# A change to a kernel

A Trainium2 kernel in Tile. Each change is traced through the code before it is run; then its result is given, and at the end why.

## The inputs

From the reference program:

~~~python
D_MODEL = 2048
BATCH = 1
SEQ = 256
DEPTH = 1
CONV_WIDTH = D_MODEL // 2
DW_CONV_SIZE = 31
SG_WIDTH = D_MODEL // 2
SG_CHUNK = 128
SG_GROUPS = 8
SG_GROUP_DIM = SG_WIDTH // SG_GROUPS
N_HEADS = D_MODEL // 128
N_KV_GROUPS = 4
HEADS_PER_GROUP = N_HEADS // N_KV_GROUPS
HEAD_DIM = D_MODEL // 32
CMP_BLOCK = 32
CMP_STRIDE = 16
CMP_HIDDEN = 4 * HEAD_DIM
SLC_BLOCK = 64
SLC_TOP_N = 16
WINDOW = 512
NSA_Q_BLOCK = 64
D_FF = 5632
FFN_CONV_SIZE = 3
A_IN = 2 * CONV_WIDTH
B_IN = 2 * SG_WIDTH
Q_IN = N_HEADS * HEAD_DIM
KV_IN = 6 * N_KV_GROUPS * HEAD_DIM
NSA_GATE_IN = 3 * N_HEADS
MERGE_IN = 3 * D_MODEL
N_IN = A_IN + B_IN + Q_IN + KV_IN + NSA_GATE_IN + MERGE_IN
EPS = 1e-6
NEG = -1e30
FORCE = 1e4
kernel_name = "hybrid_conformer_gmlp_nsa_block"
~~~

The reference program's inputs, by name, type and shape:

~~~text
x: float32 [1, 256, 2048]
norm_mix_pre: float32 [1, 2048]
norm_mix_post: float32 [1, 2048]
norm_ffn_pre: float32 [1, 2048]
norm_ffn_post: float32 [1, 2048]
w_in: float32 [1, 2048, 12848]
conv_a_w: float32 [1, 31, 1024]
conv_a_b: float32 [1, 1024]
ln_a_g: float32 [1, 1024]
ln_a_b: float32 [1, 1024]
w_a_out: float32 [1, 1024, 2048]
ln_b_g: float32 [1, 1024]
ln_b_b: float32 [1, 1024]
sg_w: float32 [1, 8, 128, 128]
sg_b: float32 [1, 8, 128]
w_b_out: float32 [1, 1024, 2048]
cmp_pe_k: float32 [1, 32, 64]
cmp_w1_k: float32 [1, 32, 64, 256]
cmp_w2_k: float32 [1, 256, 64]
cmp_pe_v: float32 [1, 32, 64]
cmp_w1_v: float32 [1, 32, 64, 256]
cmp_w2_v: float32 [1, 256, 64]
w_c_out: float32 [1, 1024, 2048]
w_o: float32 [1, 2048, 2048]
w_up: float32 [1, 2048, 11264]
ffn_conv_w: float32 [1, 3, 11264]
ffn_conv_b: float32 [1, 11264]
w_down: float32 [1, 5632, 2048]
~~~

## The kernel

This version passes the check below. Parts that the changes do not touch are left out, as marked.

~~~python
from collections import deque
from contextlib import ExitStack
import concourse.bass as bass
import concourse.tile as tile
from concourse import mybir
from concourse._compat import with_exitstack
F32 = mybir.dt.float32
R = mybir.dt.float32r
AF = mybir.ActivationFunctionType
ALU = mybir.AluOpType
AX = mybir.AxisListType
PSUM = bass.MemoryType.PSUM
D = 2048
T = 256
KT = 16
FF = 5632
NFT = FF // 128
EPS = 1e-6
EARLY = [(0, 1), (2, 3), (4, 5), (6, 7), (8, 9), (11, 12), (13, 14), (15, 16), (17, 18), (19, 20)]
LATE = [(22, 23), (24, 25), (26, 27)]
PLAIN = [*range(28, 33), 10, 21, *range(33, NFT)]
PAIRS = EARLY + LATE
FIRST = "PPPYPLYPQPLYPQPYPLYPQPYPQPYPQPYPPP"
SECOND = "PPPRRRRWYWPWYWPYGYPYPYPYPYKPYKYKYPKBPYYKK"
MADE = [(p, j) for p, steps in enumerate((FIRST, SECOND)) for j, c in enumerate(c for c in steps if c in "QY") if c == "Y"]
BA, BB, BC, BG = 2100, 2200, 2200, 2500
PR = 1000
WARM = [512] * 12 + [128] * 2
S1, S2, S3 = 6, 12, 14
TINY = 1e-30
NEG = -1e30
C_NMP, C_NFP, C_CW, C_CB, C_LG, C_LB, C_PK, C_PV, C_FW, C_FB = 0, 16, 32, 280, 288, 296, 304, 320, 336, 600
N_FP = 688
K_MK, K_CA, K_C1, K_BM, K_KM, K_RJ, K_ID, K_END = 0, 256, 288, 320, 448, 512, 516, 644
@with_exitstack
def block(ctx: ExitStack, tc: tile.TileContext, x, xf, fp, cst, rows, sgw, w1, w2, wf_a, wt_bv, wf_bu, wf_c,
          wt_vs, wf_q, wt_g, wt_p, wt_o, wf_up, wt_dn, wt_dq, out):
    nc = tc.nc
    V, S, PE, G = nc.vector, nc.scalar, nc.tensor, nc.gpsimd
    PZ = ctx.enter_context(tc.tile_pool(name="pz", bufs=1))
    P0 = ctx.enter_context(tc.tile_pool(name="p0", bufs=1))
    PH_ctx = ExitStack()
    PH = PH_ctx.enter_context(tc.tile_pool(name="ph", bufs=1, side="right"))
    PS = ctx.enter_context(tc.tile_pool(name="ps", bufs=4, space=PSUM))
    marks = set()
    PB = {}
    def banks(single, double):
        if PB:
            PB["ctx"].close()
        PB["ctx"] = ctx.enter_context(ExitStack())
        PB["pool"] = PB["ctx"].enter_context(tc.tile_pool(name=f"pb{single}{len(marks)}", bufs=single, space=PSUM))
        PB["double"] = double
    def bank(shape, name):
        return PB["pool"].tile(shape, F32, tag="bg", name=name)
    def two_banks(shape, name):
        return PB["pool"].tile(shape, F32, tag="bg2", bufs=PB["double"], name=name)
    def row(i0, n):
        return bass.AP(tensor=rows.tensor, offset=rows.offset + i0, ap=[[0, 128], [1, n]])
    bg = deque()
    debt = [0.0]
    def pump(ns):
        debt[0] = min(debt[0], 0.0) + ns if not bg else debt[0] + ns
        while bg and debt[0] > 0:
            try:
                debt[0] -= next(bg[0])
            except StopIteration:
                bg.popleft()
    uid = [0]
    behind = []
    def fetch(src, n):
        uid[0] += 1
        raw = P0.tile([128, 1024], F32, tag="wraw", bufs=5, name=f"wraw{uid[0]}")
        fetched[0] = nc.sync.dma_start(raw[:, :n], src).ins
        return raw
    fetched = [None]
    def rests(name):
        return P0.tile([128, 1152], R, tag="wlo", bufs=4, name=name)
    def spread(k):
        return k % 8 * 128 + (0, 16, 20)[(k > 0) + (k == KT - 1)]
    def split2(raw):
        hi = P0.tile([128, 1024], R, tag="whi", bufs=4, name="s" + raw.name)
        lo = rests("r" + raw.name)[:, 0:1024]
        for c in (slice(0, 512), slice(512, 1024)):
            with chained():
                a = S.activation(hi[:, c], raw[:, c], AF.Copy)
                v = V.tensor_sub(lo[:, c], raw[:, c], hi[:, c].bitcast(F32))
            chain[:] = [a.ins, v.ins]
        return hi, lo
    chain = []
    def chained():
        order = ExitStack()
        for ins in chain:
            order.enter_context(tc.issue_after(ins))
        return order
    def piece(src, n, into=None, first=None):
# ... lines 96 to 99 left out
        else:
            hi = P0.tile([128, 1024], R, tag="whi", bufs=4, name=f"whi{uid[0]}")
            lo = rests(f"wlo{uid[0]}")
        with ExitStack() as order:
            if behind:
# ... lines 105 to 108 left out
            S.activation(hi[:, :n], raw[:, :n], AF.Copy)
            if first is None:
                V.tensor_sub(lo[:, :n], raw[:, :n], hi[:, :n].bitcast(F32))
            else:
                apart(lo, raw, hi, first)
        return hi, lo
    def apart(lo, raw, hi, first, do=None):
        for a, b, to in ((0, 128, 0), (128, 1024, 144)) if first else ((0, 896, 16), (896, 1024, 916)):
            x = (lo[:, to:to + b - a], raw[:, a:b], hi[:, a:b].bitcast(F32))
            if do:
                do(V, V.tensor_sub, *x)
            else:
                V.tensor_sub(*x)
    def granule(src, feat=False):
        return [piece(src[:, a:a + 1024], 1024, first=not a if feat else None) for a in (0, 1024)]
    def ftile(src, mov):
        hs = granule(src, True)
        ps = PS.tile([128, 2, T], F32, tag="acc", name=f"ps{uid[0]}")
        mm_f(ps, hs, mov)
        return ps
    def mm_f(ps, ws, mov):
        for run in lumps(ps, ws, mov):
            run()
    def lumps(ps, ws, mov, t=None):
        ts = slice(0, T) if t is None else slice(t * 128, t * 128 + 128)
        n = 8 * len(ws)
        m = 8 if n > 8 else 7
        def h(ks):
            for k in ks:
                c = (k % 8) * 128
                ins = PE.matmul(ps[:, :, ts], lhsT=ws[k // 8][0][:, c:c + 128], rhs=mov[:, k, :, ts],
                                start=(k == 0 and not t), stop=(k == n - 1), skip_group_check=t is not None).ins
            return ins
        def l(ks):
            for k in ks:
                c = spread(k)
                ins = PE.matmul(ps[:, 1, ts], lhsT=ws[k // 8][1][:, c:c + 128], rhs=mov[:, k, 0, ts], start=False,
                                stop=False, skip_group_check=True).ins
            return ins
        return [lambda: h(range(m)), lambda: l(range(n)), lambda: h(range(m, n))]
    pe_last = [None]
    def in_line(work, *args):
        with tc.issue_after(pe_last[0]):
            pe_last[0] = work(*args)
    def mm_t(ps, xh, xl, hi, lo, first, last):
        PE.matmul(ps, lhsT=xh, rhs=hi, start=first, stop=False)
        PE.matmul(ps, lhsT=xh, rhs=lo, start=False, stop=False)
        return PE.matmul(ps, lhsT=xl, rhs=hi, start=False, stop=last).ins
    def until(name):
        while name not in marks:
            try:
                debt[0] -= next(bg[0])
            except StopIteration:
                bg.popleft()
    def mark(name):
        marks.add(name)
        yield 0
    T1 = {}
    def fsum(ps, dst, scale=1.0, rb=None):
        t1 = T1["pool"].tile([128, T], F32, tag="q", bufs=T1["bufs"], name=f"t1_{uid[0]}")
        with tc.high_priority(offset=int(PR)):
            S.activation(t1, ps[:, 1], AF.Copy)
            V.tensor_add(t1 if rb is not None else dst, ps[:, 0], t1)
            if rb is not None:
                V.scalar_tensor_tensor(dst, t1, scale, rb, op0=ALU.mult, op1=ALU.mult)
    act_last = [None]
    def rsqrt(pool, var, n, nm):
        if n == T:
            y, t = q1("rsy" + nm), q1("rst" + nm)
        else:
            y = pool.tile([128, n], F32, tag=f"rs_y{n}", bufs=2, name="rsy" + nm)
            t = pool.tile([128, n], F32, tag=f"rs_t{n}", bufs=2, name="rst" + nm)
        act_last[0] = S.activation(y, var, AF.Sqrt).ins
        V.reciprocal(y, y)
        V.tensor_mul(t, y, y)
        V.scalar_tensor_tensor(t, t, -0.5, var, op0=ALU.mult, op1=ALU.mult)
        V.scalar_tensor_tensor(y, t, 1.5, y, op0=ALU.add, op1=ALU.mult)
        return y
    fps = PZ.tile([128, N_FP], F32, name="fps")
    idn = PH.tile([128, 128], F32, name="idn")
    P1c = ExitStack()
    P1 = P1c.enter_context(tc.tile_pool(name="p1", bufs=1))
    T1["pool"], T1["bufs"] = P1, 12
    def q1(name, shape=(128, T)):
        return P1.tile(list(shape), F32, tag="q", bufs=12, name=name)
    def s16(pool, shape, dt, name):
        return pool.tile(shape, dt, tag="s16", bufs=1 if pool is P0 else 3, name=name)
    def s8(shape, dt, name):
        return P1.tile(shape, dt, tag="s8", bufs=4, name=name)
    xt = s16(P1, [128, KT, T], F32, "xt")
    raws = []
    def xin(a, b, queue=nc.sync):
        with ExitStack() as after:
            if a >= 4:
                after.enter_context(tc.issue_after(fetched[0]))
            fetched[0] = queue.dma_start(xt[:, a:b], xf[:, a:b]).ins
    xin(0, 1, S)
    S.dma_start(fps[:, 0:C_CW], fp[:, 0:C_CW])
    xin(1, 2, S)
    raws.append(fetch(wt_bv[0, :, 0:512], 512))
    nc.sync.dma_start(raws[0][:, 512:], wt_bv[0, :, 512:])
    raws.append(fetch(wt_bv[1], 1024))
    for k in range(2, 5):
        if k % 2 == 0:
            xin(k, k + 2)
        raws.append(fetch(wt_bv[k], 1024))
    warm = PZ.tile([128, 1], F32, name="warm")
    G.memset(warm, 1.0)
    S.activation(warm, warm, AF.Sqrt)
    ident = idn
    banks(4, 0)
    wz = P1.tile([128, 512], mybir.dt.bfloat16, tag="q", bufs=12, name="wz")
    G.memset(wz, 1.0)
    wp0 = PS.tile([128, 512], F32, tag="acc", name="warm0")
    for n in WARM:
        PE.matmul(wp0[:, 0:n], lhsT=wz[:, 0:128], rhs=wz[:, 0:n], start=True, stop=True)
    cs = P1.tile([128, K_END - 128], F32, name="cs")
    ones = P1.tile([128, 128], F32, name="ones")
    G.memset(ones, 1.0 / 1024)
    def diag(r, nm):
        dg = q1(f"dg{nm}", (128, 128)) if nm[0] == "h" else small(f"dg{nm}", (128, 128))
        return dg, V.tensor_scalar(dg, ident, r, None, op0=ALU.mult).ins
    def norm1(parts, nm, n=1):
        v = PZ.tile([128, n], F32, tag=f"ssv{n}", bufs=4, name="ssv" + nm)
        V.reduce_sum(v, parts, axis=AX.X)
        variance[0] = V.tensor_scalar(v, v, 1.0 / D, EPS, op0=ALU.mult, op1=ALU.add).ins
        return rsqrt(PZ, v, n, nm)
    variance = [None]
    junk = P0.tile([128, 512], mybir.dt.bfloat16, name="junk")
    hT = PH.tile([128, KT, 2, T], R, tag="hT", name="hT")
    PH.tile([128, 120], F32, name="fill")
    def enter(k):
        w = fps[:, C_NMP + k:C_NMP + k + 1]
        with chained():
            a = S.activation(hT[:, k, 0], xt[:, k], AF.Copy, scale=w)
            v = V.scalar_tensor_tensor(hT[:, k, 1], xt[:, k], w, hT[:, k, 0].bitcast(F32), op0=ALU.mult,
                                       op1=ALU.subtract)
        chain[:] = [a.ins, v.ins]
    sq = s8([128, 4, T], F32, "sq")
    def square(k):
        i = k % 3 + 1 if k else 0
        with chained():
            a = S.activation(sq[:, i], xt[:, k], AF.Square)
            if k:
                v = V.tensor_add(sq[:, 0], sq[:, 0], sq[:, i])
                chain[:] = [a.ins, v.ins]
    hbr = s16(P0, [128, 16 * T], F32, "hb")
    hb = hbr[:, 0:2304].rearrange("p (j c) -> p j c", j=8)
    rb = hbr[:, 2304:2560]
    rh = P1.tile([128, 2], F32, name="rh")
    cv = s16(P1, [128, 2, 8, T], F32, "cv")
    ca = cv[:, 0]
    vb = cv[:, 1].rearrange("p a b -> p (a b)").rearrange("p (t c) -> p t c", t=2)
    rsg = s8([128, 2, 8, 128], F32, "rsg")
    rgb = s8([128, 2, 1024], F32, "rgb")
    def tables(i):
        if i == 0:
            nc.sync.dma_start(fps[:, C_CW:], fp[:, C_CW:])
            G.tensor_scalar(fps[:, C_CW:C_CB], fps[:, C_CW:C_CB], 0.5, None, op0=ALU.mult)
        elif i == 1:
            nc.sync.dma_start(cs, cst[:, 0:K_END - 128])
        elif i == 2:
            nc.sync.dma_start(rgb.rearrange("p a n -> p (a n)"), row(4096, 2048))
        elif i == 4:
            nc.sync.dma_start(rsg[:, 0], sgw)
            for g in range(8):
                G.affine_select(rsg[:, 0, g], rsg[:, 0, g], pattern=[[1, 128]], compare_op=ALU.is_ge, fill=0.0,
                                base=0, channel_multiplier=-1)
        elif i == 5:
            nc.sync.dma_start(rsg[:, 1].rearrange("p g t -> p (g t)"), row(6144, 1024))
    def rms_sum():
        ssp = bank([128, 2], "ssp")
        for t in range(2):
            in_line(lambda: PE.matmul(ssp[:, t:t + 1], lhsT=sq[:, 0, t * 128:t * 128 + 128], rhs=ones[:, 0:1],
                                      start=True, stop=True).ins)
        with tc.high_priority(offset=int(PR)):
            v = PZ.tile([128, 2], F32, tag="ssv2", bufs=4, name="ssvx")
            V.tensor_scalar(v, ssp, 1024.0 / D, EPS, op0=ALU.mult, op1=ALU.add)
            r0 = rsqrt(PZ, v, 2, "x")
            V.tensor_scalar(rh, r0, 0.5, None, op0=ALU.mult)
            return r0, [diag(r0[:, t:t + 1], f"h{t}")[0] for t in range(2)]
    def rms_all(dgs):
        rbp = bank([128, T], "rbp")
        for t in range(2):
            in_line(lambda: PE.matmul(rbp[:, t * 128:t * 128 + 128], lhsT=ones, rhs=dgs[t], start=True, stop=True).ins)
        with tc.high_priority(offset=int(PR)):
            S.activation(rb, rbp, AF.Copy, scale=1024.0)
# ... lines 296 to 299 left out
    pv = {(cb, t): PS.tile([128, 512], F32, tag="acc", name=f"pv{cb}_{t}") for cb in range(2) for t in range(2)}
    tss = [slice(t * 128, t * 128 + 128) for t in range(2)]
    for k in range(KT):
        for j, cb in ((k, 0), (k, 1)) if k < 14 else ((14, 0), (15, 0)) if k == 15 else ():
            hi, lo = parts[j]
            c = slice(cb * 512, cb * 512 + 512)
            if k:
                for t in range(2):
                    ops = (pv[cb, t], hT[:, j, 0, tss[t]], hT[:, j, 1, tss[t]], hi[:, c], lo[:, c], False, j == KT - 1)
                    if k < 13:
                        mm_t(*ops)
# ... lines 311 to 315 left out
            for x_i, w_i in ((0, hi), (1, hi), (0, lo)):
                for t in range(2):
                    PE.matmul(pv[cb, t], lhsT=hT[:, k, x_i, tss[t]], rhs=w_i[:, c], start=(x_i == 0 and w_i is hi),
                              stop=False)
        if k == 13:
            r0, dgs = rms_sum()
        n = k + 2
        if n < KT:
            if n >= 5:
                if n in (6, 8, 10):
# ... lines 326 to 334 left out
        if k >= 4:
            for i in range((k - 3) * 16 // 9 - 1 if k > 4 else 0, (k - 2) * 16 // 9 - 1 if k < 12 else KT):
                if k < 13:
                    square(i)
        if k == 13:
            chain.clear()
    def gelus(cb):
        for t in range(2):
            with tc.high_priority(offset=int(PR)):
                S.activation(vb[:, t, cb * 512:cb * 512 + 512], pv[cb, t], AF.Gelu, scale=r0[:, t:t + 1])
    gelus(0)
    for j in (14, 15):
# ... lines 347 to 349 left out
        for t in range(2):
            in_line(mm_t, pv[1, t], hT[:, j, 0, tss[t]], hT[:, j, 1, tss[t]], hi[:, 512:], lo[:, 512:], False, j == 15)
    gelus(1)
    def lnb_gen():
        mv = P1.tile([128, 2, 2], F32, name="mv")
        st = P1.tile([128, 2, 2, 6], F32, name="bst")
# ... lines 356 to 360 left out
        var = P1.tile([128, 2], F32, name="bvar")
# ... lines 362 to 378 left out
    def conv_gen(i):
        js = (2 * i, 2 * i + 1)
        def w(j, k):
            return fps[:, C_CW + j * 31 + k:C_CW + j * 31 + k + 1]
        for j in js:
            S.activation(ca[:, j], hb[:, j, 30:286], AF.Identity, bias=fps[:, C_CB + j:C_CB + j + 1],
                         scale=w(j, 30))
        for k in range(30):
            for j in js:
                V.scalar_tensor_tensor(ca[:, j], hb[:, j, k:k + T], w(j, k), ca[:, j], op0=ALU.mult,
                                       op1=ALU.add)
                yield 400
    def lna_gen():
        def total(acc, nm):
            ps = bank([128, T], "lnp" + nm)
            PE.matmul(ps, lhsT=ones, rhs=acc, start=True, stop=True)
            return ps
# ... lines 396 to 419 left out
        for j in range(8):
            z = q1(f"lz{j}")
            g = q1(f"lg{j}")
            V.tensor_mul(ca[:, j], ca[:, j], r)
            S.activation(z, ca[:, j], AF.Identity, bias=fps[:, C_LB + j:C_LB + j + 1],
                         scale=fps[:, C_LG + j:C_LG + j + 1])
            S.activation(g, z, AF.Tanh, scale=0.5)
            V.scalar_tensor_tensor(z, g, 1.0, z, op0=ALU.add, op1=ALU.mult)
# ... lines 428 to 431 left out
    BUDGET = BA
    for j in range(8):
        pa = ftile(wf_a[2 * j], hT)
        sa = q1(f"sa{j}")
        fsum(pa, sa, rb=rb)
        pump(BUDGET)
        pg = ftile(wf_a[2 * j + 1], hT)
        tg = q1(f"tg{j}")
        fsum(pg, tg, rb=rb)
# ... lines 441 to 447 left out
    BUDGET = BB
# ... lines 449 to 464 left out
    for j in range(8):
        pu = ftile(wf_bu[j], hT)
        uu = q1(f"uu{j}")
        fsum(pu, uu, rb=rb)
# ... lines 469 to 475 left out
    BUDGET = BC
    kcv = s8([128, 2, 2, T], F32, "kcv")
    for i in range(4):
        pc = ftile(wf_c[i], hT)
        fsum(pc, kcv[:, i // 2, i % 2], rb=rb)
        pump(BUDGET)
    kcb = P1.tile([128, 2, 32], F32, name="kcb")
    vbd = P1.tile([128, 2, 4, 128], F32, name="vbd")
# ... lines 484 to 490 left out
    def cmp_prep(kv):
        bk = s8([128, 16, 2, 64], R, f"bk{kv}")
        bk_box[kv] = bk
        pe = fps[:, (C_PK, C_PV)[kv]:(C_PK, C_PV)[kv] + 16]
        for c in range(4):
            tmp = q1(f"bt{kv}{c}", (128, 4, 4, 16))
# ... lines 497 to 506 left out
    def cmp_gen(kv):
# ... lines 508 to 528 left out
        hid = P1.tile([128, 2, 64], F32, tag="hid", bufs=2, name=f"hid{kv}")
        for h in range(2):
            th = P1.tile([128, 64], F32, tag="hth", bufs=2, name=f"hth{kv}{h}")
# ... lines 532 to 556 left out
    sel = P1.tile([128, 64], F32, name="sel")
# ... lines 558 to 564 left out
    for i in range(4):
        pc = ftile(wf_c[4 + i], hT)
        fsum(pc, kk[:, i % 2, i // 2], rb=rb)
        pump(BUDGET)
    vsw = kkv[:, 1].rearrange("p (t c) -> p t c", t=2)
    gsg = P1.tile([128, 2, 48], F32, name="gsg")
    pvs = [[PS.tile([128, 304 if b == 0 else 256], F32, tag="acc", name=f"pvs{t}{b}") for b in range(2)]
           for t in range(2)]
    for b, (w, each, a0) in enumerate(((304, 3, 0), (256, 4, KT * 304))):
        for k0 in range(0, KT, each):
            ks = range(k0, min(k0 + each, KT))
            hi, lo = piece(wt_vs[:, a0 + k0 * w:a0 + (ks[-1] + 1) * w], len(ks) * w)
            for i, k in enumerate(ks):
                c = slice(i * w, i * w + w)
                for t in range(2):
                    ts = slice(t * 128, t * 128 + 128)
                    mm_t(pvs[t][b], hT[:, k, 0, ts], hT[:, k, 1, ts], hi[:, c], lo[:, c], k == 0, k == KT - 1)
            pump(BUDGET * len(ks) * w / 2240)
        for t in range(2):
            with tc.high_priority(offset=int(PR)):
# ... lines 585 to 588 left out
    V.tensor_scalar(gsgf, gsgf, 1.0, 0.5, op0=ALU.add, op1=ALU.mult)
    qf = s8([128, 8, T], F32, "qf")
    for i in range(8):
        pq = ftile(wf_q[i], hT)
        fsum(pq, qf[:, i], scale=0.125, rb=rb)
        pump(BUDGET)
    Ct_box = {}
    def cmp_attn(qt):
# ... lines 597 to 603 left out
        m = P1.tile([128, 16], F32, tag="cm", name=f"cm{qt}")
        def bc(a):
            return a[:, None, :].to_broadcast([128, 16, 16])
        def bi(a):
            return a[:, :, None].to_broadcast([128, 16, 16])
        V.tensor_add(e, psf, bc(cs[:, K_CA + qt * 16:K_CA + qt * 16 + 16]))
        V.reduce_max(m, e, axis=AX.X)
        yield 800
        V.tensor_sub(e, e, bi(m))
        S.activation(e, e, AF.Exp)
        V.tensor_mul(e, e, bc(cs[:, K_C1 + qt * 16:K_C1 + qt * 16 + 16]))
        yield 800
        V.reduce_sum(m, e, axis=AX.X)
        V.tensor_scalar(m, m, TINY, None, op0=ALU.max)
        V.reciprocal(m, m)
        m4 = m.rearrange("p (g j r) -> p g j r", g=2, j=4)
        V.tensor_mul(m4, m4, gsg[:, qt, 0:16].rearrange("p (g r j) -> p g j r", g=2, r=2))
        V.tensor_mul(e, e, bi(m))
        yield 1300
        pp = bank([128, 2, 128], f"pcp{qt}")
# ... lines 624 to 629 left out
    def in_turns(work):
        last = None
        for out, lhsT, rhs, start, stop in work:
            with ExitStack() as order:
                if last is not None:
                    order.enter_context(tc.issue_after(last))
                last = PE.matmul(out, lhsT=lhsT, rhs=rhs, start=start, stop=stop, skip_group_check=True).ins
    half = [slice(0, 64), slice(64, 128)]
    class Unit:
        def __init__(self, qt, gg, br):
            self.at = qt, gg, br
            self.nm = f"{qt}{gg}{br}"
        def scores(self):
# ... lines 643 to 649 left out
            m = self.m = P1.tile([128, 2, 8], F32, tag="am", bufs=2, name="am" + self.nm)
# ... lines 651 to 707 left out
    def attn():
        units = [Unit(qt, gg, br) for qt in range(2) for gg in range(2) for br in range(2)]
        yield from units[0].scores()
        for n, u in enumerate(units):
            if n + 1 < len(units):
                yield from units[n + 1].scores()
            yield from u.weights()
            if u.at[2] == 0:
                O = bank([128, 4, 128], "O" + u.nm)
            yield from u.values(O)
    for qt in range(2):
        bg.append(cmp_attn(qt))
    def alloc_C():
        Ct_box["t"] = s16(P1, [128, 8, 2, T], R, "Ct")
        Ct_box["ep"] = s16(P1, [128, 2, 2, 4, T], F32, "ep")
        banks(2, 1)
        yield 0
    def single():
        banks(4, 0)
        yield 0
    bg.append(alloc_C())
    bg.append(attn())
    bg.append(single())
    bg.append(mark("C"))
    BUDGET = BG
    mac = s16(P0, [128, 2, D], F32, "mac")
    mix = {}
    made = tc.dram_tile([max(len(MADE), 1), 128, 2560], F32, name="made")
    def weight_sums(quads, room):
        for n in quads:
            p, j = MADE[n]
            y = room(n)
            L, U = slice(0, 512), slice(512, 1024)
            b, a, t = y[:, 0:1024], y[:, 1024:2048], y[:, 2048:2560]
            for x in (b, a):
                V.tensor_copy(x[:, 0:1], now[0][:, 0:2].bitcast(F32)[:, 0:1] if now[0] is junk else now[0][:, 0:1].bitcast(F32))
            G.dma_start(b, wt_dq[p, j][:, 0:1024])
            G.dma_start(a, wt_dq[p, j][:, 1024:])
            yield
            yield
            V.tensor_sub(t, b[:, L], a[:, U])
            G.dma_start(made[n, :, 1024:1536], t)
            yield
            V.tensor_sub(a[:, U], a[:, U], a[:, L])
            G.dma_start(made[n, :, 0:1024], a)
            yield
            V.tensor_sub(b[:, L], b[:, L], a[:, U])
            yield
            V.tensor_sub(b[:, U], b[:, U], b[:, L])
            G.dma_start(made[n, :, 1536:], b)
            yield
            yield
    MIXER = min(len(MADE), 8)
    making, now = weight_sums(range(MIXER), lambda n: P1.tile([128, 2560], F32, tag="wsum", name=f"wsum{n}")), [None]
    def branch(bi, act_of):
        for cb in range(4):
            pg = [PS.tile([128, 512], F32, tag="acc", name=f"pg{bi}{cb}{t}") for t in range(2)]
            for q in range(4):
                hs = granule(wt_g[(bi * 4 + cb) * 4 + q])
                for k in range(4 * q, 4 * q + 4):
                    hi, lo = hs[(k % 4) // 2]
                    c = slice((k % 2) * 512, (k % 2) * 512 + 512)
                    for t in range(2):
                        ts = slice(t * 128, t * 128 + 128)
                        mm_t(pg[t], hT[:, k, 0, ts], hT[:, k, 1, ts], hi[:, c], lo[:, c], k == 0, k == KT - 1)
                now[0] = hs[1][1]
                if bi == 2:
                    next(making, None)
                    next(making, None)
                if q < 3:
                    pump(BUDGET)
            tgs = {}
            for t in range(2):
                for a in range(2):
                    tgs[t, a] = q1(f"mg{bi}{cb}{t}{a}")
                    with tc.high_priority(offset=int(PR)):
                        S.activation(tgs[t, a], pg[t][:, a * 256:a * 256 + 256], AF.Tanh, scale=rh[:, t:t + 1])
            marks.add("gates")
            pump(BUDGET)
            py = [PS.tile([128, 512], F32, tag="acc", name=f"py{bi}{cb}{t}") for t in range(2)]
            for q in range(2):
                hs = granule(wt_p[(bi * 4 + cb) * 2 + q])
                if cb == 0 and q == 0:
                    until("BAC"[bi])
                    if bi == 2:
                        mix["h"] = s16(P1, [128, KT, T], R, "mh")
                        mix["l"] = s16(P1, [128, KT, T], R, "ml")
                act = act_of()
                for k in range(4 * q, 4 * q + 4):
                    hi, lo = hs[(k % 4) // 2]
                    c = slice((k % 2) * 512, (k % 2) * 512 + 512)
                    for t in range(2):
                        ts = slice(t * 128, t * 128 + 128)
                        mm_t(py[t], act[:, k, 0, ts], act[:, k, 1, ts], hi[:, c], lo[:, c], k == 0, k == 7)
                now[0] = hs[1][1]
                if bi == 2:
                    next(making, None)
                    next(making, None)
                if q == 0:
                    pump(BUDGET)
            for t in range(2):
                for a in range(2):
                    cc = slice(cb * 512 + a * 256, cb * 512 + a * 256 + 256)
                    y = mac[:, t, cc] if bi == 0 else tgs[t, a]
                    with tc.high_priority(offset=int(PR)):
                        V.scalar_tensor_tensor(y, tgs[t, a], 1.0, py[t][:, a * 256:a * 256 + 256], op0=ALU.add,
                                               op1=ALU.mult)
                        if bi:
                            V.tensor_add(mac[:, t, cc], mac[:, t, cc], y)
            if bi == 2:
                bg.append(mix_gen(cb))
            pump(BUDGET)
    def mix_gen(cb):
        for k in range(4 * cb, 4 * cb + 4):
            pt = bank([128, T], f"pm{k}")
            for t in range(2):
                PE.transpose(pt[:, t * 128:t * 128 + 128], mac[:, t, k * 128:k * 128 + 128], ident)
            S.activation(mix["h"][:, k], pt, AF.Copy, scale=0.5)
            V.scalar_tensor_tensor(mix["l"][:, k], pt, 0.5, mix["h"][:, k].bitcast(F32), op0=ALU.mult,
                                   op1=ALU.subtract)
            yield 500
    branch(0, lambda: Bt_box["t"])
    branch(1, lambda: At)
    until("A")
    branch(2, lambda: Ct_box["t"])
    for _ in making:
        pass
    mh, ml = mix["h"], mix["l"]
# ... lines 836 to 841 left out
    ss1 = [PZ.tile([128, 4], F32, tag="ss4", bufs=3, name=f"ss1{t}") for t in range(2)]
    ss2 = PZ.tile([128, 2, 8], F32, tag="ss8", name="ss2")[:, :, 0:4]
    po = {}
    def wo(cb, p):
        return wt_o[cb * 4 + p // 2][:, (p % 2) * 1024:(p % 2) * 1024 + 1024]
    def mm_o(cb, t, p, hl, halves=(0, 1)):
        if p == 0 and 0 in halves:
            po[cb, t] = PS.tile([128, 512], F32, tag="acc", name=f"po{cb}_{t}")
        ts = slice(t * 128, t * 128 + 128)
        for i in halves:
            k = 2 * p + i
            last = mm_t(po[cb, t], mh[:, k, ts], ml[:, k, ts], hl[0][:, i * 512:i * 512 + 512],
                        hl[1][:, i * 512:i * 512 + 512], k == 0, k == KT - 1)
        return last
    def done_o(cb, t):
        cc = slice(cb * 512, cb * 512 + 512)
        S.activation(junk, po[cb, t], AF.Square, accum_out=ss1[t][:, cb:cb + 1])
        if cb < 3:
            V.tensor_mul(y1[:, t, cc], po[cb, t], rw[:, cc])
# ... lines 861 to 869 left out
    def fixed(eng, op, *args, **kw):
        with ExitStack() as order:
            order.enter_context(tc.high_priority())
            for ins in seq.get(eng, ()):
                order.enter_context(tc.issue_after(ins))
            seq[eng] = [op(*args, **kw).ins]
    def order_of(last):
        seq[V] = seq[S] = list(last)
    def enter2(t, k):
        pt = bank([128, 128], f"ptf{t}{k}")
        ts = slice(t * 128, t * 128 + 128)
        tr = PE.transpose(pt, y1[:, t, k * 128:k * 128 + 128], ident)
        w = fps[:, C_NFP + k:C_NFP + k + 1]
        if t == 0 and k < 14:
            order_of(order2)
        fixed(S, S.activation, h2[:, k, 0, ts], pt, AF.Copy, scale=w)
        fixed(V, V.scalar_tensor_tensor, h2[:, k, 1, ts], pt, w, h2[:, k, 0, ts].bitcast(F32), op0=ALU.mult,
              op1=ALU.subtract)
        order2[:] = seq[S] + seq[V]
        return tr.ins
    order2 = []
    HELD = [(2, 5), (2, 6), (2, 7)] + [(3, p) for p in range(8)]
# ... lines 892 to 902 left out
    h2k = PH.tile([128, 4, 2, 1024], R, tag="hT", name="h2k")
    into = [h2k[:, i] for i in range(4)] + [None] * 4 + [s8([128, 2, 1024], R, f"kept{i}") for i in range(3)]
    held = []
    ws2 = [[], []]
    for (cb, p), dst in zip(HELD, into):
        held.append(piece(wo(cb, p), 1024, None if dst is None else [dst]))
        mm_o(cb, 0, p, held[-1])
        if p == 7:
# ... lines 911 to 913 left out
    for n, (cb, p) in enumerate(HELD):
        for i in range(2):
# ... lines 916 to 919 left out
            if (n, i) == (3, 1):
                h2 = PH.tile([128, KT, 2, T], R, tag="hT", name="h2T")
            k = 2 * n + i - 7
            if k == 14:
                order_of(order2)
                fixed(S, S.activation, junk, po[3, 1], AF.Square, accum_out=ss1[1][:, 3:4])
            for k in ([k] if 0 <= k < 14 else [14, 15] if k == 14 else []):
                in_line(enter2, 0, k)
# ... lines 928 to 936 left out
    pu2 = [PS.tile([128, 2, T], F32, tag="acc", name=f"pu{f}") for f in range(2)]
    def up_hi(f, ks, t):
        ts = slice(t * 128, t * 128 + 128)
        for k in ks:
            ins = PE.matmul(pu2[f][:, :, ts], lhsT=ws2[f][k // 8][0][:, k % 8 * 128:k % 8 * 128 + 128],
                            rhs=h2[:, k, :, ts], start=(k == 0 and t == 0), stop=(k == KT - 1 and t == 1),
                            skip_group_check=True).ins
        return ins
    def up_lo(f, ks):
        for k in ks:
            ins = PE.matmul(pu2[f][:, 1], lhsT=ws2[f][k // 8][1][:, spread(k):spread(k) + 128],
                            rhs=h2[:, k, 0], start=False, stop=False, skip_group_check=True).ins
        return ins
    def residual(c):
        cc = slice(c * 512, c * 512 + 512)
        fixed(V, V.scalar_tensor_tensor, y1[:, 1, cc], y1[:, 1, cc], r1, x2[:, 1, cc], op0=ALU.mult, op1=ALU.add)
    v1 = PZ.tile([128, 1], F32, tag="ssv1", bufs=4, name="ssvo1")
    r1 = PZ.tile([128, 1], F32, tag="rs_y1", bufs=2, name="rsyo1")
    t1 = PZ.tile([128, 1], F32, tag="rs_t1", bufs=2, name="rsto1")
    fixed(V, V.reduce_sum, v1, ss1[1], axis=AX.X)
    fixed(V, V.tensor_scalar, v1, v1, 1.0 / D, EPS, op0=ALU.mult, op1=ALU.add)
    fixed(S, S.activation, r1, v1, AF.Sqrt)
    hi, lo = P0.tile([128, 1024], R, tag="whi", bufs=4, name="whilast"), rests("wlolast")
# ... lines 960 to 964 left out
    fixed(V, V.scalar_tensor_tensor, r1, t1, 1.5, r1, op0=ALU.add, op1=ALU.mult)
    quarter = [range(4 * c, 4 * c + 4) for c in range(4)]
    in_line(up_hi, 0, range(KT), 0)
    in_line(up_hi, 1, range(12), 0)
    for c in range(4):
# ... lines 970 to 974 left out
        if c == 0:
            residual(2)
            fixed(V, V.tensor_mul, y1[:, 1, 1536:], po[3, 1], rw[:, 1536:])
            in_line(up_hi, 1, range(12, KT), 0)
        elif c == 1:
            residual(3)
# ... lines 981 to 989 left out
    P2 = ctx.enter_context(tc.tile_pool(name="p2", bufs=1))
    P2b_ctx = ExitStack()
    sums_of = [P2.tile([128, 2, 5, 3, 128], R, name="se")]
    early = [P2.tile([128, 11 * T], F32, tag=tag, bufs=4, name="made" + tag) for tag in ("gh", "gl")]
    gh = [P2.tile([128, 11, T], R, tag="gh", bufs=4, name=f"gh{i}") for i in range(4)]
    gl = [P2.tile([128, 11, T], R, tag="gl", bufs=4, name=f"gl{i}") for i in range(4)]
    P2b = P2b_ctx.enter_context(tc.tile_pool(name="p2b", bufs=1))
    T1["pool"], T1["bufs"] = P2b, 2
    def small(name, shape=(128, T), dt=F32):
        return P2b.tile(list(shape), dt, tag="fa", bufs=5, name=name)
    rb2 = junk.bitcast(F32)
    now[0] = junk
    ones2 = small("ones2", (128, 128))
    G.memset(ones2, 1.0)
    raw = [fetch(wf_up[2][:, a:a + 1024], 1024) for a in (0, 1024)]
    hs = []
    for i in range(2):
        hi, lo = P0.tile([128, 1024], R, tag="whi", bufs=4, name=f"whif2{i}"), rests(f"wlof2{i}")
# ... lines 1008 to 1010 left out
    with ExitStack() as order:
        order.enter_context(tc.high_priority())
        for ins in seq[V] + seq[S]:
            order.enter_context(tc.issue_after(ins))
        junk3 = small("junk3", (128, 512), mybir.dt.bfloat16)
        for t in range(2):
            for c in range(4):
# ... lines 1018 to 1021 left out
                else:
                    S.activation(junk, xc, AF.Square, accum_out=ss2[:, t, c:c + 1])
        r2 = norm1(ss2, "f", 2)
    kept_y = tc.dram_tile([128, 2, D], F32, name="kept_y")
# ... lines 1026 to 1028 left out
    def sums_at(j):
        return sums_of[j // 5][:, 0, j % 5], sums_of[j // 5][:, 1, j % 5]
    making = [weight_sums(range(MIXER + x, len(MADE), 2), lambda n: early[(n - MIXER) % 2]) for x in range(2)]
    pu2.append(PS.tile([128, 2, T], F32, tag="acc", name="pu2"))
    for run in lumps(pu2[2], hs, h2):
# ... lines 1034 to 1037 left out
            PE.matmul(rbp2[:, t * 128:t * 128 + 128], lhsT=ones2, rhs=diag(r2[:, t:t + 1], f"f{t}")[0], start=True,
                      stop=True)
    S.activation(rb2, rbp2, AF.Copy)
    H1, H2 = slice(0, 128), slice(128, T)
    def g2(k, ts):
        return gh[k // 11][:, k % 11, ts], gl[k // 11][:, k % 11, ts]
    def loose(eng, op, *args, **kw):
        return op(*args, **kw)
    def sums(st, a0, a1, k0, dst, do=loose):
        h, l = g2(k0, H2)
        do(V, V.tensor_add, st[:, 1], a0[:, H2], a1[:, H2])
        do(V, V.tensor_sub, st[:, 2], st[:, 1], a0[:, H1])
        do(V, V.tensor_sub, st[:, 3], a1[:, H1], st[:, 2])
        do(S, S.activation, dst[0], st[:, 1:4], AF.Copy)
        do(V, V.tensor_sub, st[:, 0], a0[:, H1], a0[:, H2])
        do(S, S.activation, h, st[:, 0], AF.Copy)
        do(V, V.tensor_sub, dst[1], st[:, 1:4], dst[0].bitcast(F32))
        do(V, V.tensor_sub, l, st[:, 0], h.bitcast(F32))
    for i in range(NFT):
        acc = []
        if i == 31:
            for steps in making:
                for _ in steps:
                    pass
        for v in range(2):
            f = 2 * i + v
            if (2 * i + v) % 3 == 0:
                for steps in making:
                    next(steps, None)
            with tc.issue_after(pe_last[0]):
                pu = pu2[f] if f < 3 else ftile(wf_up[f], h2)
            s = P2b.tile([128, T], F32, tag="fs", bufs=2, name=f"fs{f}")
            fsum(pu, s, rb=rb2)
            now[0] = s
            a = small(f"fa{f}")
            w = [fps[:, C_FW + f * 3 + k:C_FW + f * 3 + k + 1] for k in range(3)]
            S.activation(a, s, AF.Identity, bias=fps[:, C_FB + f:C_FB + f + 1], scale=w[2])
            V.scalar_tensor_tensor(a[:, 1:T], s[:, 0:T - 1], w[1], a[:, 1:T], op0=ALU.mult, op1=ALU.add)
            V.scalar_tensor_tensor(a[:, 2:T], s[:, 0:T - 2], w[0], a[:, 2:T], op0=ALU.mult, op1=ALU.add)
            acc.append(a)
        S.activation(acc[0], acc[0], AF.Silu)
        V.tensor_mul(acc[0], acc[0], acc[1])
        ts = H1 if i in [k for k, _ in EARLY] else slice(0, T)
        h, l = g2(i, ts)
        S.activation(h, acc[0][:, ts], AF.Copy)
        V.tensor_sub(l, acc[0][:, ts], h.bitcast(F32))
        for j, (k0, k1) in enumerate(EARLY):
            if i == k0:
                first = acc[0]
            elif i == k1:
                st = P2b.tile([128, 4, 128], F32, tag="st", name=f"st{j}")
                sums(st, first, acc[0], k0, sums_at(j))
    P2b_ctx.close()
    PH_ctx.close()
    P2c = ctx.enter_context(tc.tile_pool(name="p2c", bufs=1))
    P2d = ctx.enter_context(tc.tile_pool(name="p2d", bufs=1, side="right"))
    res = P2d.tile([128, 2, D], F32, name="res")
    gain = P2d.tile([128, 1024], F32, name="gain")
    sums_of.append(P2c.tile([128, 2, len(LATE), 3, 128], R, name="sl"))
    ss3 = PZ.tile([128, 2, 8], F32, tag="ss8", name="ss3")
    G.memset(ss3, 0.0)
    nc.sync.dma_start(gain, row(2048, 1024))
    order_of(())
    def high(hi, x):
        fixed(S, S.activation, hi, x, AF.Copy)
    def rest(lo, x, hi):
        fixed(V, V.tensor_sub, lo, x, hi.bitcast(F32))
    def cycle(makers):
        n = [0]
        def take(name, *args):
            n[0] += 1
            return makers[(n[0] - 1) % len(makers)](name, *args)
        return take
    def spare(x):
        return lambda name, dt=R: P2d.tile([128, 1024], dt, tag=f"y{x}", name=name)
    def extra(x):
        return lambda name, dt=R: P2c.tile([128, 1024], dt, tag=f"x{x}", name=name)
    def tagged(tag, bufs, dtype):
        return [lambda name, dt=dtype: P0.tile([128, 1024], dt, tag=tag, bufs=bufs, name=name)] * bufs
    raws_of = cycle(tagged("wraw", 5, F32) + [spare(0)])
    whi = cycle(tagged("whi", 4, R))
    wlo = cycle([lambda name, dt=R: rests(name)[:, 0:1024]] * 4)
    scratch = cycle([extra(0)])
    count = [0]
    def load(src, n=1024):
        count[0] += 1
        to = raws_of(f"u{count[0]}", F32)
        nc.sync.dma_start(to[:, :n], src)
        return to
    def split(x, into=None):
        hi, lo = into or (whi(f"h{count[0]}"), wlo(f"l{count[0]}"))
        high(hi, x)
        rest(lo, x, hi)
        return hi, lo
    def weights(src, into=None):
        return split(load(src), into)
    def fourth(tag):
        return P2c.tile([128, 512], R, tag=tag, name=f"{tag}_{count[0]}")
    class Pair:
        def __init__(self, p):
            self.p = p
            main = [PS.tile([128, 512], F32, tag="acc", name=f"pd{p}a{i}") for i in range(4)]
            side = [bank([128, 512], f"pd{p}b{i}") for i in range(4)]
            if not p:
                main, side = side, main
            self.c = [main[0:2], main[2:4]]
            self.p1, self.p5, self.p6, self.p7 = side
            self.begun, self.left = set(), {}
        def mm(self, bank, a, w, last=False):
            first = id(bank) not in self.begun
            self.begun.add(id(bank))
            for j, (x, y) in enumerate(((0, 0), (0, 1), (1, 0))):
                ins = PE.matmul(bank, lhsT=a[x], rhs=w[y], start=first and j == 0, stop=last and j == 2).ins
            return ins
        def plain(self, i):
            hi, lo = weights(wt_dn[self.p, i])
            for n in range(2):
                c = slice(n * 512, n * 512 + 512)
                for t in range(2):
                    in_line(self.mm, self.c[t][n], g2(PLAIN[i], (H1, H2)[t]), (hi[:, c], lo[:, c]),
                            self.p == 0 and i == len(PLAIN) - 1)
        def quad(self, j):
            if (self.p, j) in MADE:
                m = made[MADE.index((self.p, j))]
                b, a, t = (weights(x) for x in (wt_dq[self.p, j][:, 0:1024], m[:, 0:1024], m[:, 1024:2048]))
                return self.seven(j, b, a, t, split(load(m[:, 2048:], 512)[:, 0:512], (fourth("h4"), fourth("l4"))))
            b, a = (load(wt_dq[self.p, j][:, x:x + 1024]) for x in (0, 1024))
            L, U = slice(0, 512), slice(512, 1024)
            t = scratch(f"t{self.p}{j}", F32)
            (hb, lb), (ha, la), (ht, lt) = ((whi(f"h{x}{self.p}{j}"), wlo(f"l{x}{self.p}{j}")) for x in "bat")
            h4, l4 = fourth("h4"), fourth("l4")
            high(hb, b)
# ... lines 1170 to 1181 left out
        def seven(self, j, b, a, t, f):
            k0, k1 = PAIRS[j]
            last = j == len(PAIRS) - 1
            L, U = slice(0, 512), slice(512, 1024)
            sh, sl = sums_at(j)
            s1, s2, s4 = ((sh[:, i], sl[:, i]) for i in range(3))
            for bank_, act, (h, l), c in (
# ... lines 1189 to 1191 left out
                    (self.c[1][0], g2(k1, H2), f, L)):
                side = any(bank_ is x for x in (self.p1, self.p5, self.p6, self.p7))
                in_line(self.mm, bank_, act, (h[:, c], l[:, c]), last and side)
        def at(self, t, n):
            x = (2 * self.p + n) * 512
            return res[:, t, x:x + 512]
        def combine(self):
            fixed(S, S.activation, self.at(0, 0), self.p1, AF.Copy)
            fixed(V, V.tensor_add, self.at(1, 0), self.p6, self.at(0, 0))
            fixed(V, V.tensor_add, self.at(0, 1), self.p5, self.at(1, 0))
            fixed(V, V.tensor_add, self.at(1, 1), self.p7, self.at(0, 1))
            fixed(V, V.tensor_add, self.at(1, 0), self.p7, self.at(1, 0))
        def result(self, t, n, do):
            r, col = self.at(t, n), 2 * self.p + n
            do(V, V.tensor_add, r, self.c[t][n], r)
            do(S, S.activation, junk, r, AF.Square, accum_out=ss3[:, t, col:col + 1])
        def result2(self, t, n):
            r, col, ps = self.at(t, n), 2 * self.p + n, self.c[t][n]
            a, b = slice(0, 256), slice(256, 512)
            V.tensor_add(r[:, a], ps[:, a], r[:, a])
            S.activation(junk[:, a], r[:, a], AF.Square, accum_out=ss3[:, t, col:col + 1])
            V.tensor_add(r[:, b], ps[:, b], r[:, b])
            V.scalar_tensor_tensor(junk[:, b], r[:, b], 1.0, r[:, b], op0=ALU.mult, op1=ALU.mult,
                                   accum_out=ss3[:, t, col + 1:col + 2])
        def weigh(self, t, n, do=loose):
            do(V, V.tensor_mul, self.at(t, n), self.at(t, n), gain[:, n * 512:n * 512 + 512])
    def late(j):
        k0, k1 = LATE[j]
        tmp = scratch(f"sums{j}", F32)
        a = tmp[:, 0:512].rearrange("p (k t) -> p k t", k=2)
        gi, gk = divmod(k0, 11)
        fixed(V, V.tensor_add, a, gh[gi][:, gk:gk + 2].bitcast(F32), gl[gi][:, gk:gk + 2].bitcast(F32))
        sums(tmp[:, 512:].rearrange("p (s t) -> p s t", s=4), a[:, 0], a[:, 1], k0, sums_at(len(EARLY) + j), fixed)
    def keep():
        n = len(kept)
        into = None
        if n < SECOND.count("K") - 2:
            kt = P2.tile([128, 11, T], R, tag=("gh", "gl")[n % 2], bufs=4, name=f"kept{n}")
            into = [kt[:, 4 * x:4 * x + 4].rearrange("p b c -> p (b c)") for x in range(2)]
        k = SECOND.count("P") + n
        kept.append((PLAIN[k], weights(wt_dn[1, k], into)))
    first, kept = Pair(0), []
    i = j = n = 0
    for c in FIRST:
        if c == "P":
            first.plain(i)
# ... lines 1238 to 1246 left out
    i = j = n = 0
    for c in SECOND:
        if c == "P":
            second.plain(i)
# ... lines 1251 to 1269 left out
    P2d.tile([128, 120], F32, name="fill2")
    for t in range(2):
        for n in range(2):
            c = slice(n * 512, n * 512 + 512)
            for k, (hi, lo) in kept:
                in_line(second.mm, second.c[t][n], g2(k, (H1, H2)[t]), (hi[:, c], lo[:, c]), k == PLAIN[-1])
            if n:
                S.activation(warm, ss3[:, 0, 2:3], AF.Sqrt)
# ... lines 1278 to 1291 left out
def _layout(inp):
# ... lines 1293 to 1297 left out
    def feat(w, cols):
        k = w.shape[0] // 128
        w = w[:, cols].reshape(k, 128, -1, 128)
        return c(w.transpose(2, 1, 0, 3)).reshape(w.shape[2], 128, k * 128)
    def tok(w, cols):
        k = w.shape[0] // 512
        w = w[:, cols].reshape(k, 4, 128, -1, 512)
        return c(w.transpose(3, 0, 2, 1, 4)).reshape(w.shape[3] * k, 128, 2048)
    def pm(a, n):
        a = a.reshape(-1, n, 128)
        return a.transpose(2, 1, 0).reshape(128, -1)
# ... lines 1309 to 1317 left out
    wt_vs = np.concatenate([wt_vs[:, :, 0:304].reshape(128, -1), wt_vs[:, :, 304:].reshape(128, -1)], axis=1)
    up_cols = np.concatenate([np.concatenate([ar(128) + 128 * i, FF + ar(128) + 128 * i]) for i in range(NFT)])
    c_rows = q_cols - 4096
    wt_p = np.concatenate([tok(w, slice(None)) for w in
# ... lines 1322 to 1324 left out
    def halves(a):
        a = a.reshape(16, 2, 64, *a.shape[2:])
        return c(a.swapaxes(0, 1).swapaxes(1, 2)).reshape(128, 16, *a.shape[3:])
# ... lines 1328 to 1332 left out
    def paired(a):
        return a[..., up_cols]
    fp = np.concatenate([
        pm(g["norm_mix_pre"][0], 16), pm(g["norm_ffn_pre"][0], 16), pm(g["conv_a_w"][0], 8),
        pm(g["conv_a_b"][0], 8), pm(g["ln_a_g"][0], 8), pm(g["ln_a_b"][0], 8),
        halves(g["cmp_pe_k"][0]), halves(g["cmp_pe_v"][0]),
        pm(paired(g["ffn_conv_w"][0]), 2 * NFT), pm(paired(g["ffn_conv_b"][0]), 2 * NFT)], axis=1)
    rows = np.concatenate([g["norm_mix_post"][0], g["norm_ffn_post"][0], g["ln_b_g"][0], g["ln_b_b"][0],
                           g["sg_b"][0].reshape(-1)])
    dn = g["w_down"][0].reshape(NFT, 128, 2, 2, 512).transpose(2, 0, 3, 1, 4)
    plain = c(dn[:, PLAIN].transpose(0, 1, 3, 2, 4)).reshape(2, len(PLAIN), 128, 1024)
    k0, k1 = [k for k, _ in PAIRS], [k for _, k in PAIRS]
    quads = np.concatenate([dn[:, k1, 1], dn[:, k1, 0], dn[:, k0, 0], dn[:, k0, 1]], axis=3)
# ... lines 1346 to 1358 left out
    return {
        "x": c(g["x"].reshape(2, 128, D)), "xf": c(g["x"].reshape(T, KT, 128).transpose(2, 1, 0)), "fp": c(fp), "cst": cst, "rows": c(rows),
        "sgw": c(g["sg_w"][0].transpose(2, 0, 1)), "w1": w1, "w2": w2,
        "wf_a": feat(w_in, a_cols), "wt_bv": c(w_in[:, 3072:4096].reshape(KT, 128, 1024)), "wf_bu": feat(w_in, slice(2048, 3072)),
        "wf_c": feat(w_in, c_cols), "wt_vs": wt_vs, "wf_q": feat(w_in, q_cols), "wt_g": tok(w_in, g_cols),
        "wt_p": wt_p, "wt_o": tok(g["w_o"][0], slice(None)), "wf_up": feat(g["w_up"][0], up_cols),
        "wt_dn": plain, "wt_dq": quads,
    }
def kernel(**inputs):
# ... lines 1368 to 1373 left out
    for name, a in lay.items():
        arrays[f"in_{name}_dram"] = a
        args.append(nc.dram_tensor(f"in_{name}_dram", a.shape, mybir.dt.from_np(a.dtype), kind="ExternalInput").ap())
    args.append(nc.dram_tensor("out_0_dram", (2, 128, D), F32, kind="ExternalOutput").ap())
# ... lines 1378 to 1382 left out
~~~

## The check

Each version is built for the chip and then run in the instruction-level simulator with its race detector on. The run must end, and the outputs must be finite and agree with the reference within bounds. A version can fail by a data race, a semaphore race, a deadlock, NaN or inf, wrong values, a read of memory that it has not written, or a refusal by the build. The simulator fills memory that was never written with NaN and refuses most reads of bytes that still belong to an earlier tile. Tile gives a tile its slot at its first write; tiles of one tag take their slots in the order in which the code first writes them, while other ready work may be reordered; a deadlock over slots is found when the kernel is built.

## Change 1, to the kernel above

~~~diff
--- before.py
+++ after.py
@@ -17,11 +17,11 @@
 NFT = FF // 128
 EPS = 1e-6
 EARLY = [(0, 1), (2, 3), (4, 5), (6, 7), (8, 9), (11, 12), (13, 14), (15, 16), (17, 18), (19, 20)]
-LATE = [(22, 23), (24, 25), (26, 27)]
-PLAIN = [*range(28, 33), 10, 21, *range(33, NFT)]
+LATE = [(22, 23), (24, 25)]
+PLAIN = [*range(26, 33), 10, 21, *range(33, NFT)]
 PAIRS = EARLY + LATE
-FIRST = "PPPYPLYPQPLYPQPYPLYPQPYPQPYPQPYPPP"
-SECOND = "PPPRRRRWYWPWYWPYGYPYPYPYPYKPYKYKYPKBPYYKK"
+FIRST = "PPYPPYPLQPPYLYPPPPQPQQPPPYYPYPQPPP"
+SECOND = "PPPRRRRYWPWYPWPYWQGQPYPQPYKPPKQPPYPPPBQQKK"
 MADE = [(p, j) for p, steps in enumerate((FIRST, SECOND)) for j, c in enumerate(c for c in steps if c in "QY") if c == "Y"]
 BA, BB, BC, BG = 2100, 2200, 2200, 2500
 PR = 1000
@@ -733,6 +733,9 @@
     mac = s16(P0, [128, 2, D], F32, "mac")
     mix = {}
     made = tc.dram_tile([max(len(MADE), 1), 128, 2560], F32, name="made")
+    def after(x):
+        y = now[0][:, 0:2].bitcast(F32)[:, 0:1] if now[0] is junk else now[0][:, 0:1].bitcast(F32)
+        V.tensor_copy(x[:, 0:1], y)
     def weight_sums(quads, room):
         for n in quads:
             p, j = MADE[n]
@@ -740,11 +743,12 @@
             L, U = slice(0, 512), slice(512, 1024)
             b, a, t = y[:, 0:1024], y[:, 1024:2048], y[:, 2048:2560]
             for x in (b, a):
-                V.tensor_copy(x[:, 0:1], now[0][:, 0:2].bitcast(F32)[:, 0:1] if now[0] is junk else now[0][:, 0:1].bitcast(F32))
+                after(x)
             G.dma_start(b, wt_dq[p, j][:, 0:1024])
             G.dma_start(a, wt_dq[p, j][:, 1024:])
             yield
             yield
+            after(t)
             V.tensor_sub(t, b[:, L], a[:, U])
             G.dma_start(made[n, :, 1024:1536], t)
             yield
@@ -757,7 +761,7 @@
             G.dma_start(made[n, :, 1536:], b)
             yield
             yield
-    MIXER = min(len(MADE), 8)
+    MIXER = min(len(MADE), 6)
     making, now = weight_sums(range(MIXER), lambda n: P1.tile([128, 2560], F32, tag="wsum", name=f"wsum{n}")), [None]
     def branch(bi, act_of):
         for cb in range(4):
@@ -771,8 +775,7 @@
                         ts = slice(t * 128, t * 128 + 128)
                         mm_t(pg[t], hT[:, k, 0, ts], hT[:, k, 1, ts], hi[:, c], lo[:, c], k == 0, k == KT - 1)
                 now[0] = hs[1][1]
-                if bi == 2:
-                    next(making, None)
+                if bi >= 1:
                     next(making, None)
                 if q < 3:
                     pump(BUDGET)
@@ -800,8 +803,7 @@
                         ts = slice(t * 128, t * 128 + 128)
                         mm_t(py[t], act[:, k, 0, ts], act[:, k, 1, ts], hi[:, c], lo[:, c], k == 0, k == 7)
                 now[0] = hs[1][1]
-                if bi == 2:
-                    next(making, None)
+                if bi >= 1:
                     next(making, None)
                 if q == 0:
                     pump(BUDGET)
@@ -1114,8 +1116,8 @@
         return lambda name, dt=R: P2c.tile([128, 1024], dt, tag=f"x{x}", name=name)
     def tagged(tag, bufs, dtype):
         return [lambda name, dt=dtype: P0.tile([128, 1024], dt, tag=tag, bufs=bufs, name=name)] * bufs
-    raws_of = cycle(tagged("wraw", 5, F32) + [spare(0)])
-    whi = cycle(tagged("whi", 4, R))
+    raws_of = cycle(tagged("wraw", 5, F32) + [spare(1)])
+    whi = cycle(tagged("whi", 4, R) + [spare(0)])
     wlo = cycle([lambda name, dt=R: rests(name)[:, 0:1024]] * 4)
     scratch = cycle([extra(0)])
     count = [0]
~~~

### Trace

1. Hunks in order.
 - (a) `LATE` drops (26, 27), `PLAIN` gains 26 and 27, and `FIRST` and `SECOND` are rewritten. This touches `MADE`, `sums_of[2]`, the `kept` tiles of tags gh/gl and the layout indices.
 - (b) A helper `after(x)` is added: a VectorE copy of one column of `now[0]` into `x[:, 0:1]`.
 - (c) `weight_sums` calls it for b and a, and newly for t.
 - (d) `MIXER` goes from 8 to 6.
 - (e) `making` steps once per granule from `bi >= 1`, instead of twice in `bi == 2` (two places).
 - (f) `raws_of` uses `spare(1)` (tag y1), and `whi` becomes a cycle of five with `spare(0)` (tag y0).

2. Hunk (a), counts. `PLAIN` has 7 + 2 + 11 = 20 entries and `PAIRS` has 12. `FIRST` has 34 letters: 20 P, 7 Y, 5 Q, 2 L. `SECOND` has 16 P, 4 K, 6 Y, 6 Q, 4 R, 4 W, one G and one B. So pair 0 runs 20 plains and 12 quads. Pair 1 runs 16 plains, 4 kept and 12 quads. `k = SECOND.count("P") + n` gives 16..19, features 40..43, so no feature is skipped or taken twice. All 44 features appear once: 24 in pairs, 20 in `PLAIN`.

3. Is a sum read before it is made? The Q/Y letters of `FIRST` run YYQYYQQQYYYQ. j = 10 falls at letter 29 and j = 11 at letter 31, while L stands at letters 8 and 13. `late(0)` and `late(1)` write `sums_at(10)` and `sums_at(11)` in `sums_of[2]`, whose shape now has `len(LATE)` = 2 entries. `late` reads rows 22..25 of gh[2]/gl[2] and overwrites `g2(k0, H2)` for 22 and 24. Their matmul readers are quads 10 and 11, which come later. Closed.

4. Are 26 and 27 complete as plain features? They are not in `EARLY`, so `ts` is `slice(0, T)` and `h, l = g2(i, ts)` fills both halves; `plain` reads H1 and H2. The layout builds `plain` from `dn[:, PLAIN]` and `quads` from `PAIRS`, so rows follow the new lists. Weight and activation match.

5. The stop flags. Pair 0 stops its c banks at `i == len(PLAIN) - 1`, and `FIRST` ends QPPP, so no quad adds afterwards. Side banks stop at j = 11. In `SECOND` quads 10 and 11 (letters 39, 40) precede the final loop, whose last feature is `PLAIN[-1]` = 43. The first matmul of each bank comes from `begun`. No group is reopened.

6. Kept tiles. `SECOND.count("K") - 2` is 2, so kept0 takes a gh slot and kept1 a gl slot; kept2 and kept3 take whi/wlo. Is the old tile still read? kept0 comes at letter 27, after nine plains (indices 0..8, hence features 10 and 21) and quads 0..7. gh[0] holds 0..10, read by quads 0..4 and plain 10: all issued earlier. The same holds for gl[0] at letter 30. kept2 and kept3 stand at letters 41 and 42, with no later taker of a whi or wlo. No slot waits for a reader that comes after it.

7. R, W, G, B. Their handlers are left out. R precedes every W, and the fourth W (letter 17) precedes G (19). Quads 0..9 are done before B (38), so if B reuses the early sums nothing later reads them. The first second-pair quad now follows RRRR directly. Its side tiles reuse "bg" banks whose readers, the R results, come earlier in the code, so the slot wait has its release ahead of it.

8. Hunks (b) and (c): who writes what `after` reads? In the mixer `now[0] = hs[1][1]` is set before every `next`, and that `lo` had columns 0:n written by `V.tensor_sub(lo[:, :n], ...)`. In the FFN it is `s`, written by `fsum`, or `junk`, whose bytes were last written through `rb2` by `S.activation(rb2, rbp2, AF.Copy)`. The tile is the newest of its tag at the call, so its slot has not passed on. `junk` is cut to two bf16 and bitcast, one fp32; `lo` is 4 bytes per element. The operands are SBUF [128, 1], legal on VectorE.

9. Does `after(t)` spoil t? `V.tensor_sub(t, b[:, L], a[:, U])` then rewrites all 512 columns. In the FFN one `early` tile serves several quads, so `after(t)` overwrites a column that the previous `G.dma_start(made[n, :, 1024:1536], t)` read. The tile is the same, so the write-after-read edge is tracked. That DMA depends only on earlier VectorE work, so there is no cycle.

10. Hunk (d). `MADE` has 13 entries. Mixer quads are 0..5; FFN generators take 6, 8, 10, 12 and 7, 9, 11, and `(n - MIXER) % 2` gives each its own `early` tile. The longer one needs 28 yields. The `% 3` steps give 21 by f = 60, and `i == 31` flushes the rest before gh[3]/gl[3] (first written at i = 33) need the early slots. The `made` columns read in `quad` have not moved.

11. Hunk (e). Each branch makes 4 × (4 + 2) = 24 steps, so 48 over two. Six quads need 42 yields and one ending step. "wsum" has one buffer: the second tile's first write waits for the first tile's out-going DMAs, all issued earlier in the code. Starting in branch 1 adds no tag to P1.

12. Hunk (f), slots. `spare(x)` makes [128, 1024] of 4-byte elements, right for both R and F32. A made quad takes three whi and three wlo, and five and four exist. Each reuse waits for matmuls issued earlier, and `fixed` keeps ScalarE and VectorE in code order. kept2 or kept3 may land on y0, with no taker afterwards. The body of Q in `quad` is partly left out.

13. Hunk (f), space. Tag y1 adds 4096 bytes per partition and the smaller "sl" returns 3072 (9216 to 6144): net 1024. Printed tiles beyond PZ and P0 in the last phase: P2 105472 + P2c 14336 + P2d 29152 = 148960. In the FFN phase: P2 105472 + P2b 11264 + PH 33760 = 150496, larger by 1536 and unchanged. The peak stays there as far as the printed lines show; hidden tiles cannot be counted.

14. Forecast. The riskiest new accesses are kept0 over gh[0], closed by the nine plains and quads 0..4 ahead of the first K, and the extra 1024 bytes, which stay under the FFN peak on the printed tiles. No fault is certain or likely on any schedule; the remaining doubt is in the left-out handlers and space. A pass is expected.

Verdict before the run: it passes the check (chance of passing: 83 in 100).

### Result

The version passed the check. It also gave the right result on a Trainium2 chip.

## Why change 1 passed

A near version deadlocked:

~~~text
DeadlockException: Deadlock detected!
Tile yb_14991 (needed by I-14992, InstDMACopy from kernel.py::1264) is waiting for a slot of tag 's16' of pool 'p0' (bufs=1); all of that tag's slots are held by se2_8119.
Tile u114_14994 (needed by I-14995, InstDMACopy from kernel.py::1126) is waiting for a slot of tag 'y2' of pool 'p2d' (bufs=1); all of that tag's slots are held by u108_14923.
Tile kept2_14918 (needed by I-14921, InstActivation from kernel.py::876) is waiting for a slot of tag 'gh' of pool 'p2' (bufs=4); all of that tag's slots are held by gh1_8071, gh2_8072, gh3_8073, kept0_14764.
[cut]
~~~

From that version to this one (the hunks that bear on the fault; 9 others are left out):

~~~diff
--- before.py
+++ after.py
@@ -21,6 +21,6 @@
 PLAIN = [*range(26, 33), 10, 21, *range(33, NFT)]
 PAIRS = EARLY + LATE
-FIRST = "PPPYPLYPQPPLYPQPPYPQPYPQPPYPQPYPPP"
-SECOND = "PPPRRRRWYPWYPWPYWYGPQYPYPKYPPKYPKYPKBPQYKK"
+FIRST = "PPYPPYPLQPPYLYPPPPQPQQPPPYYPYPQPPP"
+SECOND = "PPPRRRRYWPWYPWPYWQGQPYPQPYKPPKQPPYPPPBQQKK"
 MADE = [(p, j) for p, steps in enumerate((FIRST, SECOND)) for j, c in enumerate(c for c in steps if c in "QY") if c == "Y"]
 BA, BB, BC, BG = 2100, 2200, 2200, 2500
~~~

The tightest place is where a kept weight takes a gh or gl slot from activations. `if n < SECOND.count("K") - 2:` lets all but the last two K steps do so, in the order gh, gl, gh, gl.

The passing `SECOND` has 4 K. Only kept0 and kept1 take such slots, those of gh0 and gl0 (features 0..10). Their last readers, quads 0..4 and plain 10 (index 7), precede the first K, which follows quads 0..7 and nine plains.

The near `SECOND` has 6 K, so four tiles are taken. kept2 needs the slot of gh1 (features 11..21). Only quads 0..8 stand before the third K; quad 9, pair (19, 20), follows it and reads `g2(k1, H2)`, which is gh1. The message says so: kept2 waits on 'gh', held by gh1, gh2, gh3 and kept0. `fixed` puts quad 9's ScalarE splits behind kept2's copy and `in_line` keeps TensorE in code order, so gh1 is never released. The waits of yb and u114 are likely consequences.

The kernel before the change also had 6 K, but quads 0..9 precede its third K. The slot-order rule comes from the check's text; the blocked slot from the message.

The trace in hindsight. Step 6 decided it: it counted two kept tiles, named the readers of gh0 and gl0, and placed them before letters 27 and 30. Recounted: 16 P, 4 K, quads 0..7 before the first K, plain indices 0..8. The byte totals of step 13 (150496 against 148960) and the yields of steps 10 and 11 (28 and 21; 42 and 48) recount correctly.

Steps 7, 12 and 13 rested partly on left-out lines: the R, W, G and B handlers, the Q body, and unseen tiles. The pass settles that this build found space and no slot cycle. The correct result on the chip supports the ordering there.

To carry over. When a step string is reordered in a kernel whose later tiles reuse activation slots, count which old tile each new one displaces. Then check that every reader of that tile stands earlier in the string, because engine work held in code order turns a later reader into a deadlock.
